# A change to a kernel

A Trainium2 kernel in raw Bass for eight cores. Each change is traced through the code before it is run; then its result is given, and at the end why.

## The inputs

From the reference program:

~~~python
D_MODEL = 1024
BATCH = 32
SEQ = 2048
DEPTH = 1
DEC_BATCH = 8
DEC_SEQ = 2048
PAST_LEN = 128
MLA_HEADS = 8
QK_NOPE = 128
QK_ROPE = 64
QK_HEAD = QK_NOPE + QK_ROPE
V_HEAD = 128
Q_LORA = 256
KV_LORA = 256
ROPE_THETA = 10000.0
Q_BLOCK = 128
CONV_DIM = 512
CONV_WIDTH = 31
D_FF = 4 * D_MODEL
EPS = 1e-6
IN_COLS = Q_LORA + KV_LORA + QK_ROPE + 2 * CONV_DIM + 2 * D_MODEL
SPLITS = [Q_LORA, Q_LORA + KV_LORA, Q_LORA + KV_LORA + QK_ROPE, Q_LORA + KV_LORA + QK_ROPE + 2 * CONV_DIM]
kernel_name = "gated_mla_conformer_encoder"
def setup_inputs(seed: int = 0) -> dict:
    key = jax.random.key(seed)
    ks = jax.random.split(key, 20)
    def w(k, shape, fan_in):
        return jax.random.normal(k, shape, jnp.float32) * (fan_in ** -0.5)
    def gain(k, shape):
        return 1.0 + 0.05 * jax.random.normal(k, shape, jnp.float32)
    def bias(k, shape):
        return 0.01 * jax.random.normal(k, shape, jnp.float32)
    L = DEPTH
    return {
        "x_prompt": jax.random.normal(ks[0], (BATCH, SEQ, D_MODEL), jnp.float32),
        "x_sample": jax.random.normal(ks[1], (DEC_BATCH, DEC_SEQ, D_MODEL), jnp.float32),
        "g_mix": gain(ks[2], (L, D_MODEL)),
        "w_in": w(ks[3], (L, D_MODEL, IN_COLS), D_MODEL),
        "g_q_lat": gain(ks[4], (L, Q_LORA)),
        "w_uq": w(ks[5], (L, Q_LORA, MLA_HEADS * QK_HEAD), Q_LORA),
        "g_kv_lat": gain(ks[6], (L, KV_LORA)),
        "w_ukv": w(ks[7], (L, KV_LORA, MLA_HEADS * (QK_NOPE + V_HEAD)), KV_LORA),
        "g_qk_q": gain(ks[8], (L, QK_HEAD)),
        "g_qk_k": gain(ks[9], (L, QK_HEAD)),
        "w_o_attn": w(ks[10], (L, MLA_HEADS * V_HEAD, D_MODEL), MLA_HEADS * V_HEAD),
        "w_dw": w(ks[11], (L, CONV_WIDTH, 1, CONV_DIM), CONV_WIDTH),
        "b_dw": bias(ks[12], (L, CONV_DIM)),
        "g_conv_ln": gain(ks[13], (L, CONV_DIM)),
        "b_conv_ln": bias(ks[14], (L, CONV_DIM)),
        "w_o_conv": w(ks[15], (L, CONV_DIM, D_MODEL), CONV_DIM),
        "w_out": w(ks[16], (L, D_MODEL, D_MODEL), D_MODEL),
        "g_ffn": gain(ks[17], (L, D_MODEL)),
        "w_ff1": w(ks[18], (L, D_MODEL, D_FF), D_MODEL),
        "w_ff2": w(ks[19], (L, D_FF, D_MODEL), D_FF),
    }
~~~

## The kernel

This version passes the check below. Parts that the changes do not touch are left out, as marked.

~~~python
import numpy as np
from contextlib import ExitStack
import concourse.bass as bass
import concourse.mybir as mybir
from concourse.bass_utils import run_bass_kernel_spmd
F32 = mybir.dt.float32
BF16 = mybir.dt.bfloat16
AF = mybir.ActivationFunctionType
ALU = mybir.AluOpType
D = 1024
H = 8
QKH = 192
# ... lines 13 to 19 left out
QB = 512
VS = 130
# ... lines 22 to 25 left out
class Op:
    __slots__ = ("eng", "fn", "waits", "sig", "sigval", "dma_key", "dma_val")
class Sched:
    ENGS = ("pe", "act", "dve", "pool", "sp")
    def __init__(self, nc, es, tag):
        self.nc = nc
        self.es = es
        self.tag = tag
        self.streams = {e: [] for e in self.ENGS}
        self.recs = {}
        self.dma_cnt = {}
        self.nops = 0
# ... lines 38 to 58 left out
    def _scan(self, reg, is_write, deps, eng=None):
        name, lo, hi, p0, p1 = reg
        rr = name == "psum"
        for r in self.recs.get(name, ()):
            if r[0] < hi and lo < r[1] and r[2] < p1 and p0 < r[3]:
                if is_write or r[5] or (rr and r[4].eng != eng):
                    kind = "raw" if (r[5] and not is_write) else "other"
                    prev = deps.get(r[4])
# ... lines 67 to 78 left out
    def add(self, eng, fn, reads=(), writes=(), dma_key=None):
# ... lines 80 to 94 left out
        for p, kind in deps.items():
            if p.dma_key is not None:
                waits.append(("dma", p.dma_key, 16 * self.dma_cnt[p.dma_key]))
# ... lines 98 to 107 left out
        if dma_key is not None:
            self.dma_cnt[dma_key] = self.dma_cnt.get(dma_key, 0) + 1
# ... lines 110 to 120 left out
        reads = [in_]
# ... lines 122 to 125 left out
        writes = [out] + ([accum] if accum is not None else [])
# ... lines 127 to 135 left out
        reads = [in0]
# ... lines 137 to 149 left out
        reads = [in0, in1]
# ... lines 151 to 154 left out
    def copy(self, eng, out, in_):
        if eng == "act":
            self.add("act", lambda e: e.activation(out=out, in_=in_, func=AF.Copy), reads=[in_], writes=[out])
        else:
            self.add(eng, lambda e: e.tensor_copy(out=out, in_=in_), reads=[in_], writes=[out])
    def memset(self, eng, out, val):
        self.add(eng, lambda e: e.memset(out, val), writes=[out])
    def dma(self, out, in_, key, reads=(), writes=(), slow=False, eng="sp"):
        kw = {"allow_slow_non_contiguous": True} if slow else {}
        self.add(eng, lambda e: e.dma_start(out=out, in_=in_, **kw), reads=reads, writes=writes, dma_key=key)
    def final_wait(self):
# ... lines 166 to 172 left out
        op.waits = [("dma", k, 16 * c) for k, c in self.dma_cnt.items()]
        self.streams["sp"].append(op)
    def emit(self):
# ... lines 176 to 187 left out
        def run(ename, eng):
            waited = {}
            for op in self.streams[ename]:
                for w in op.waits:
                    if w[0] == "dma":
# ... lines 193 to 196 left out
                    if val > waited.get(sid, 0):
# ... lines 198 to 206 left out
        with nc.Block() as block:
            @block.tensor
            def _(e):
                run("pe", e)
            @block.scalar
            def _(e):
                run("act", e)
            @block.vector
            def _(e):
                run("dve", e)
            @block.gpsimd
            def _(e):
                run("pool", e)
            @block.sync
            def _(e):
                run("sp", e)
class BufPool:
    def __init__(self, items):
        self.free = list(items)
    def get(self):
        assert self.free, "buffer pool exhausted (emission-order bug)"
        return self.free.pop(0)
    def put(self, x):
        self.free.append(x)
    def take(self, x):
# ... lines 232 to 234 left out
        raise AssertionError("requested buffer not free (emission-order bug)")
class WStream:
    def __init__(self, sch, ring, units):
        self.sch = sch
        self.ring = ring
        self.units = units
        self.R = ring.shape[1]
        self.freeslots = list(range(self.R))
        self.next_load = 0
        self.next_get = 0
        self.loaded = {}
    def pump(self):
        while self.freeslots and self.next_load < len(self.units):
            s = self.freeslots.pop(0)
            src, reg, ready = self.units[self.next_load]
            ready()
            n = src.shape[1]
            self.sch.dma(out=self.ring[:, s, 0:n], in_=src, key=("w", s), reads=[reg], writes=[self.ring[:, s, :]])
            self.loaded[self.next_load] = s
            self.next_load += 1
    def get(self):
        self.pump()
        i = self.next_get
        self.next_get += 1
        assert i in self.loaded, "weight ring too small for simultaneous units"
        s = self.loaded[i]
        return (i, self.ring[:, s, :])
    def done(self, h):
        s = self.loaded.pop(h[0])
        self.freeslots.append(s)
        self.pump()
UNITS = ([("Q1", 2048), ("A1", 2560), ("A20", 4096), ("A21", 4096), ("A3", 4096), ("UQ", 3072)]
         + [("M%d" % c, 3584) for c in range(8)] + [("O%d" % h, 4096) for h in range(2)]
         + [("F%d_%d" % (q, u), 4096) for q in range(2) for u in range(4)]
# ... lines 269 to 276 left out
class Flow:
    def __init__(self):
        self.T = 0.0
        self.heap = []
        self.flags = set()
        self.tick = None
# ... lines 283 to 288 left out
    def pop(self):
        assert self.heap, "nothing left to run (emission-order bug)"
# ... lines 291 to 294 left out
    def get(self, pool):
        while not pool.free:
            self.pop()
        return pool.get()
# ... lines 299 to 313 left out
    def merge(self, *streams):
        tot = [max(sum(c for c, _ in st), 1e-9) for st in streams]
# ... lines 316 to 331 left out
def build_program(nseq, S):
    NT = S // 128
    NB = S // QB
    NBLK = nseq * NB
    assert S % QB == 0
# ... lines 337 to 339 left out
    x_d = din("x", [nseq, S, D])
# ... lines 341 to 344 left out
    rope_d = din("rope", [128, 2, NT, 64])
    y_d = nc.dram_tensor("y", [nseq, S, D], F32, kind="ExternalOutput").ap()
    def scr(name, shape, dt=BF16):
        return nc.dram_tensor(name, list(shape), dt, kind="Internal").ap()
    sW = {n: scr("sW_" + n, [128, c]) for n, c in UNITS}
    sT = scr("sT", [2, 128, NT, 2, 64], F32)
    sK = [scr("sK%d" % p, [8, 128, S]) for p in range(2)]
    sV = [scr("sV%d" % p, [8, 128, NT * VS]) for p in range(2)]
    sU = [scr("sU%d" % p, [4, 128, S + 32]) for p in range(2)]
    sL = scr("sL", [NBLK, 128, 2 * QB])
    sX = scr("sX", [NBLK, 128, 8 * QB])
    def dreg(name, lo=0, hi=1):
        return ("dram_" + name, lo, hi, 0, 1)
    with ExitStack() as es:
# ... lines 359 to 361 left out
        SLOT = S + NT * VS + VS
        KTr = sb("KTr", [128, 2, S], BF16)
        kvr = sb("kvr", [128, 2, SLOT], BF16)
        rk = sb("rk", [128, 2, NT, 8], F32)
# ... lines 366 to 368 left out
        wuq = sb("wuq", [128, 3072], BF16)
        QTn = sb("QTn", [128, 8, QB], BF16)
        QTr = sb("QTr", [128, 8, QB], BF16)
# ... lines 372 to 380 left out
        W16 = sb("W16", [128, 4096 + 8 * 4 * VS], BF16)
# ... lines 382 to 405 left out
        Vst = W16[:, 4096:4096 + 8 * 4 * VS].rearrange("p (h t n) -> p h t n", h=8, n=VS)
# ... lines 407 to 409 left out
        prf = pring_v[:, :, :].rearrange("p a n -> p (a n)")
        tbq = prf[:, 0:1536]
        junkq = prf[:, 2048:2560]
        Kr = [kvr[:, p, 0:S] for p in range(2)]
        Vr = [kvr[:, p, S:S + NT * VS].rearrange("p (t n) -> p t n", n=VS) for p in range(2)]
        g_mix = cst[:, 0:8]
        g_ffn = cst[:, 8:16]
        g_ql = cst[:, 16:18]
        g_kvl = cst[:, 18:20]
        gqn = cst[:, 20:21]
        gkn = cst[:, 21:22]
        gln = cst[:, 22:26]
        bln = cst[:, 26:30]
        bdw = cst[:, 30:34]
        wdc = cst[:, 34:34 + 4 * CW].rearrange("p (i j) -> p i j", i=4)
        ss4 = st[:, 0:4]
        ssA4 = st[:, 8:12]
        ssQA = st[:, 16:24]
        sskpe = st[:, 24:28]
        ssk = st[:, 32:64].rearrange("p (t h) -> p t h", h=8)
        zk = st[:, 64:96].rearrange("p (t h) -> p t h", h=8)
        ssq = st[:, 96:128].rearrange("p (t h) -> p t h", h=8)
        rq = st[:, 160:192].rearrange("p (t h) -> p t h", h=8)
        lsum = st[:, 192:196]
        lssq = st[:, 196:200]
        lmean = st[:, 200:204]
        lmsq = st[:, 204:208]
        lvar = st[:, 208:212]
        rcp = st[:, 240:248].rearrange("p (a t) -> p a t", a=2)
        rs4 = st[:, 256:260]
        rsA4 = st[:, 264:268]
        rsQA = st[:, 272:280]
        lrs = st[:, 288:292]
        sch = Sched(nc, es, "m")
        pbank = [psum[:, i, :] for i in range(8)]
        pa = BufPool(pbank[0:5])
        pf = BufPool(pbank[5:8])
        pring = BufPool([pring_v[:, i, :] for i in range(8)])
        def wu(n):
            return (sW[n], dreg("W_" + n, 0, 4096), lambda: prep_upto(last_piece[n]))
        units = []
# ... lines 451 to 458 stand in the diff
            if i + NB < NBLK:
                units += uA[0:4]
            if i > 0:
                units += uF
            if i + NB < NBLK:
                units += uA[4:]
# ... lines 465 to 470 stand in the diff
        for name, c in UNITS:
            for c0 in range(0, c, 1024):
                pieces.append((name, c, c0, min(1024, c - c0)))
        NI, NO = len(stg_in), len(stg_out)
        prep_pos = [0]
        def prep_load(p):
# ... lines 477 to 489 stand in the diff
        def prep_upto(p):
            while prep_pos[0] - 2 < p and prep_pos[0] <= len(pieces):
                prep()
        def prep_all():
            prep_upto(len(pieces))
        def prep():
            p = prep_pos[0]
            prep_pos[0] += 1
            LK = NI - 1
            if p < len(pieces):
                if p == 0:
                    for k in range(LK):
                        prep_load(k)
                prep_cast(p)
            if 0 <= p - 1 < len(pieces):
                prep_store(p - 1)
            if p < len(pieces) and p + LK < len(pieces):
                prep_load(p + LK)
        sch.dma(out=xa[:, 0, :], in_=x_d[0, 0:128, :], key=("xa", 0), writes=[xa[:, 0, :]])
        sch.dma(out=xa[:, 1, :], in_=x_d[0, 128:256, :], key=("xa", 1), writes=[xa[:, 1, :]])
        sch.dma(out=cst[:], in_=gpk, key="cst", writes=[cst[:]])
        sch.memset("pool", mhalf[:], -0.5)
        sch.memset("pool", ident[:], 0.0)
        sch.add("pool", lambda e: e.affine_select(out=ident[:], in_=ident[:], compare_op=ALU.not_equal, fill=1.0,
                                                  base=0, pattern=[[-1, 128]], channel_multiplier=1),
                reads=[ident[:]], writes=[ident[:]])
        sch.memset("pool", identf[:], 0.0)
# ... lines 517 to 525 stand in the diff
            sch.dma(out=sU[p][:, :, 0:16].rearrange("i p n -> p i n"), in_=zv, key="uz",
                    reads=[krd[:]], writes=[dreg("U%d" % p, 0, 16)])
            sch.dma(out=sU[p][:, :, S + 16:S + 32].rearrange("i p n -> p i n"), in_=zv, key="uz",
                    reads=[krd[:]], writes=[dreg("U%d" % p, S + 16, S + 32)])
        sch.ts("dve", cst[:, 34:34 + 4 * CW], cst[:, 34:34 + 4 * CW], 0.5, ALU.mult)
        sch.ts("dve", cst[:, 22:30], cst[:, 22:30], 0.5, ALU.mult)
        tcs = gm[:, :, :].rearrange("p a n -> p (a n)")[:, 0:2 * NT * 64].rearrange("p (c t d) -> p c t d", c=2, d=64)
        tqk = x1buf[:, :, :].rearrange("p a n -> p (a n)")[:, 0:4 * NT * 64].rearrange("p (q t c d) -> p q t c d", q=2, c=2, d=64)
        gro = th[:, :, 0:64]
        sch.dma(out=tcs, in_=rope_d, key="tcs", writes=[gm[:]])
        for qi, gvec in enumerate((g_qk_q, g_qk_k)):
            sch.dma(out=gro[:, 2 * qi, :], in_=gvec[128:192].partition_broadcast(128), key="gro", writes=[th[:]])
            sch.dma(out=gro[:, 2 * qi + 1, 0:32], in_=gvec[160:192].partition_broadcast(128), key="gro", writes=[th[:]])
            sch.dma(out=gro[:, 2 * qi + 1, 32:64], in_=gvec[128:160].partition_broadcast(128), key="gro", writes=[th[:]])
        for qi in (1, 0):
            for cs in range(2):
                sch.tt("dve", tqk[:, qi, :, cs, :], tcs[:, cs, :, :],
                       gro[:, 2 * qi + cs:2 * qi + cs + 1, :].broadcast_to([128, NT, 64]), ALU.mult)
            sch.dma(out=sT[qi], in_=tqk[:, qi, :, :, :], key=("tqk", qi), reads=[x1buf[:]], writes=[dreg("T%d" % qi)])
        tbk = [latn[:, :, :].rearrange("p a n -> p (a n)"), latq[:, :, :].rearrange("p a n -> p (a n)")]
        M1 = 0.216
        T1 = 0.056
        fl = Flow()
        later = fl.later
        def gT(g, n):
            return g.rearrange("p (k o) -> p k o", o=1).broadcast_to([128, n, 128])
        def norm_chain(xin, ss, rs, t, dst, g, end=None):
            def a():
                sch.act(junk[:, :], xin, AF.Square, accum=ss[:, t:t + 1])
                later(1.5, b)
            def b():
                sch.rsqrt(rs[:, t:t + 1], ss[:, t:t + 1], 1.0 / D, EPS, mhalf[:, 0:1])
                later(1.3, c)
            def c():
                sch.ts("dve", xn[:, t % 2, :], xin, rs[:, t:t + 1], ALU.mult)
                later(1.3, d)
            def d():
                bT = fl.get(pf)
                bTb = bT.bitcast(BF16)
                for k in range(8):
                    sch.tr(bTb[:, k * 128:(k + 1) * 128], xn[:, t % 2, k * 128:(k + 1) * 128], ident[:])
                fl.T += 8 * T1
                later(0.2, lambda: e(bT, bTb))
            def e(bT, bTb):
                sch.tt("dve", dst[:, :, t * 128:(t + 1) * 128], bTb.rearrange("p (k n) -> p k n", n=128), gT(g, 8), ALU.mult)
                pf.put(bT)
                if end is not None:
                    end()
            a()
        def xa_load(j, t):
            if j == 0 and t < 2:
                return
            s, b = divmod(j, NB)
            r0 = b * QB + t * 128
            sch.dma(out=xa[:, t % 2, :], in_=x_d[s, r0:r0 + 128, :], key=("xa", t % 2), writes=[xa[:, t % 2, :]])
        def norm_A(j):
            out = []
            def first():
                xa_load(j, 0)
                xa_load(j, 1)
            for t in range(4):
                def end(t=t):
                    fl.flags.add(("nt", j, t))
                    if t < 2:
                        xa_load(j, t + 2)
                    if t == 3:
                        sch.dma(out=sX[j], in_=xTA[:, :, :].rearrange("p k n -> p (k n)"), key="sx",
                                reads=[xTA[:]], writes=[dreg("X%d" % j)])
                        fl.flags.add(("nA", j))
                def go(t=t, end=end):
                    if t >= 2:
                        fl.need(("nt", j, t - 2))
# ... lines 598 to 604 stand in the diff
            L = []
            z = {}
            def begin():
                fl.need(("nA", j))
                sch.dma(out=tabsK[:], in_=sT[1][:, b * 4:(b + 1) * 4, :, :], key="tabk", reads=[dreg("T1")], writes=[tabsK[:]])
                z["q"] = W.get()
                z["a"] = W.get()
                z["bky"] = fl.get(pf)
            L.append((0.0, begin))
            def lat1(t):
                bk = z[t] = fl.get(pf)
                w = z["q"][1]
                for k in range(8):
                    sch.mm(bk[:, 0:256], xTA[:, k, t * 128:(t + 1) * 128], w[:, k * 256:(k + 1) * 256], k == 0, k == 7)
            def lat2(t):
                bk = z[t]
                bky = z["bky"]
                w = z["a"][1]
                for k in range(8):
                    sch.mm(bk[:, 256:512], xTA[:, k, t * 128:(t + 1) * 128], w[:, k * 320:k * 320 + 256], k == 0, k == 7)
                for k in range(8):
                    sch.mm(bky[:, t * 64:(t + 1) * 64], xTA[:, k, t * 128:(t + 1) * 128], w[:, k * 320 + 256:(k + 1) * 320], k == 0, k == 7)
                if t == 3:
                    W.done(z["q"])
                    W.done(z["a"])
                later(5.2 * M1 + 0.2, lambda: lat3(t))
            def lat3(t):
                bk = z[t]
                sch.act(junk[:, 0:256], bk[:, 0:256], AF.Square, accum=ssQA[:, 2 * t:2 * t + 1])
                sch.act(junk[:, 256:512], bk[:, 256:512], AF.Square, accum=ssQA[:, 2 * t + 1:2 * t + 2])
                sch.act(junk[:, 512:576], z["bky"][:, t * 64:(t + 1) * 64], AF.Square, accum=sskpe[:, t:t + 1])
                later(1.2, lambda: lat4(t))
            def lat4(t):
                sch.rsqrt(rsQA[:, 2 * t:2 * t + 2], ssQA[:, 2 * t:2 * t + 2], 1.0 / KVL, EPS, mhalf[:, 0:2])
                later(1.3, lambda: lat5(t))
            def lat5(t):
                bk = z[t]
                sch.ts("dve", latq[:, t, :], bk[:, 0:256], rsQA[:, 2 * t:2 * t + 1], ALU.mult)
                sch.ts("dve", latn[:, t, :], bk[:, 256:512], rsQA[:, 2 * t + 1:2 * t + 2], ALU.mult)
                pf.put(bk)
# ... lines 645 to 647 left out
            for t in range(4):
                L.append((4 * M1, lambda t=t: lat1(t)))
                L.append((5.2 * M1, lambda t=t: lat2(t)))
# ... lines 651 to 663 left out
            def conv_g(p):
                if p % 2 == 0:
                    z["c"] = W.get()
                w = z["c"][1]
                bg = fl.get(pf)
# ... lines 669 to 675 left out
            def conv_a(p):
                w = z["c"][1]
                ba = fl.get(pf)
                for k in range(8):
                    o = ((p % 2 * 2) * 8 + k) * 128
                    sch.mm(ba[:, :], w[:, o:o + 128], xTA[:, k, :], k == 0, k == 7)
                if p % 2 == 1:
                    W.done(z["c"])
                def ev():
                    sch.stt(ust[:, p, :], gsb[:, p % 2, :], 1.0, ba[:, :], ALU.add, ALU.mult)
                    pf.put(ba)
                    sch.dma(out=sU[par][p, :, 16 + tok0:16 + tok0 + QB], in_=ust[:, p, :], key=("us", p),
                            reads=[ust[:, p, :]], writes=[("dram_U%d" % par, 16 + tok0, 16 + tok0 + QB, p, p + 1)])
                    if p == 3:
                        fl.flags.add(("A1", j))
                later(8 * M1 + 0.2, ev)
            def lat_T(t):
                fl.need(("krope", j))
                bT = fl.get(pf)
                bTb = bT.bitcast(BF16)
                sch.tr(bTb[:, 0:128], latn[:, t, 0:128], ident[:])
                sch.tr(bTb[:, 128:256], latn[:, t, 128:256], ident[:])
                sch.tr(bTb[:, 256:384], latq[:, t, 0:128], ident[:])
                sch.tr(bTb[:, 384:512], latq[:, t, 128:256], ident[:])
                sch.tr(bTb[:, 512:640], krd[:, t, :], ident[:])
                c = slice(t * 128, (t + 1) * 128)
                def ev():
                    sch.tt("dve", latT[:, :, c], bTb[:, 0:256].rearrange("p (c n) -> p c n", n=128), gT(g_kvl, 2), ALU.mult)
                    sch.tt("dve", qlst[:, :, c], bTb[:, 256:512].rearrange("p (c n) -> p c n", n=128), gT(g_ql, 2), ALU.mult)
                    sch.copy("act", KTr[:, par, tok0 + t * 128:tok0 + (t + 1) * 128], bTb[:, 512:640])
                    pf.put(bT)
                    if t == 3:
                        sch.dma(out=sL[j], in_=qlst[:, :, :].rearrange("p c n -> p (c n)"), key="ql",
                                reads=[qlst[:]], writes=[dreg("L%d" % j)])
                        fl.flags.add(("latT", j))
                later(5 * T1 + 0.2, ev)
            for p in range(4):
                L.append((8 * M1, lambda p=p: conv_g(p)))
                if p >= 2:
                    L.append((5 * T1, lambda p=p: lat_T(2 * (p - 2))))
                L.append((8 * M1, lambda p=p: conv_a(p)))
# ... lines 717 to 723 stand in the diff
            z = {}
            L = []
            def begin():
                fl.need(("latT", j))
                sch.memset("pool", Vst[:, :, :, 128:VS], 1.0)
                z["kv"] = W.get()
            L.append((0.0, begin))
            def kv_k(t, hf):
                w = z["kv"][1]
                bk = fl.get(pf)
                for c in range(2):
                    sch.mm(bk[:, :], latT[:, c, t * 128:(t + 1) * 128],
                           w[:, c * 2048 + hf * 512:c * 2048 + (hf + 1) * 512], c == 0, c == 1)
                def ev():
                    for h in range(4):
                        sch.act(junk[:, h * 128:(h + 1) * 128], bk[:, h * 128:(h + 1) * 128], AF.Square,
                                accum=ssk[:, t, hf * 4 + h:hf * 4 + h + 1])
                    sch.copy("dve", tbk[t % 2][:, hf * 512:(hf + 1) * 512], bk[:, :])
                    pf.put(bk)
                    if hf == 1:
                        fl.flags.add(("k", j, t))
                later(2 * M1 + 0.2, ev)
            def kv_v(t, hf):
                w = z["kv"][1]
                bk = fl.get(pf)
                for c in range(2):
                    sch.mm(bk[:, :], latT[:, c, t * 128:(t + 1) * 128],
                           w[:, c * 2048 + 1024 + hf * 512:c * 2048 + 1024 + (hf + 1) * 512], c == 0, c == 1)
                if t == 3 and hf == 1:
                    W.done(z["kv"])
                def ev():
                    sch.copy("act", Vst[:, hf * 4:(hf + 1) * 4, t, 0:128], bk.rearrange("p (h n) -> p h n", n=128))
                    pf.put(bk)
                    if t == 3 and hf == 1:
                        sch.dma(out=sV[par][:, :, b * 4 * VS:(b + 1) * 4 * VS].rearrange("h p n -> p h n"),
                                in_=Vst.rearrange("p h t n -> p h (t n)"), key="vs",
                                reads=[Vst], writes=[dreg("V%d" % par, b, b + 1)])
                        fl.flags.add(("V", j))
                later(2 * M1 + 0.2, ev)
            def kv_back(t):
                fl.need(("k", j, t))
                bT = fl.get(pf)
# ... lines 766 to 768 left out
                def ev():
# ... lines 770 to 773 left out
                    if t == 3:
                        sch.dma(out=sK[par][:, :, tok0:tok0 + QB].rearrange("h p n -> p h n"), in_=Kst, key="ks",
                                reads=[Kst], writes=[dreg("K%d" % par, b, b + 1)])
                        fl.flags.add(("K", j))
                later(8 * T1 + 0.2, ev)
            for t in range(4):
                L.append((2 * M1, lambda t=t: kv_k(t, 0)))
                L.append((2 * M1, lambda t=t: kv_v(t, 0)))
                L.append((2 * M1, lambda t=t: kv_k(t, 1)))
                L.append((2 * M1, lambda t=t: kv_v(t, 1)))
                if t > 0:
                    L.append((8 * T1, lambda t=t: kv_back(t - 1)))
            L.append((8 * T1, lambda: kv_back(3)))
            return L
        def load_xTc(j):
            sch.dma(out=xTc[:, :, :].rearrange("p k n -> p (k n)"), in_=sX[j], key="xtc",
                    reads=[dreg("X%d" % j)], writes=[xTc[:]])
        def load_x1(j):
            s, b = divmod(j, NB)
            for t in range(4):
                r0 = b * QB + t * 128
                sch.dma(out=x1buf[:, t, :], in_=x_d[s, r0:r0 + 128, :], key=("x1", t), writes=[x1buf[:, t, :]])
        def stage_C(j, nxtA, nxtC):
            s, b = divmod(j, NB)
            tok0 = b * QB
            L = []
            z = {}
            nA_first, nA = norm_A(nxtA) if nxtA is not None else (None, [])
            for c in range(8):
                def ga(c=c):
                    z["w"] = W.get()
# ... lines 805 to 811 left out
                    bk = fl.get(pf)
# ... lines 813 to 818 left out
                def ao():
                    fl.need(("attn", j))
                    w = z["w"][1]
                    bk = fl.get(pf)
# ... lines 823 to 828 left out
                def gc():
                    w = z["w"][1]
                    bk = fl.get(pf)
# ... lines 832 to 837 left out
                def co(c=c):
                    fl.need(("uact", j))
                    w = z["w"][1]
                    bk = fl.get(pf)
                    for k in range(4):
                        sch.mm(bk[:, :], w[:, (8 + k) * 128:(9 + k) * 128], uact[:, k, :], k == 0, k == 3)
                    W.done(z["w"])
                    def ev():
                        sch.stt(mtmp[:, 1, :], gsb[:, 1, :], 1.0, bk[:, :], ALU.add, ALU.mult)
                        pf.put(bk)
                        later(0.9, ev2)
                    def ev2():
                        sch.tt("pool", mT[:, c, :], mtmp[:, 0, :], mtmp[:, 1, :], ALU.add)
                        if c == 7:
                            fl.flags.add(("mT", j))
                    later(4 * M1 + 0.2, ev)
                L += [(8 * M1, ga), (8 * M1, gc), (8 * M1, ao), (4 * M1, co)]
                if c >= 3 and nA:
                    L.append(nA.pop(0))
            L += nA
            def outp(t, hf):
                if t == 0 and hf == 0:
                    fl.need(("mT", j))
                    z["o"] = [W.get(), W.get()]
                bk = fl.get(pf)
                w = z["o"][hf][1]
                for k in range(8):
                    sch.mm(bk[:, :], mT[:, k, t * 128:(t + 1) * 128], w[:, k * 512:(k + 1) * 512], k == 0, k == 7)
                if t == 3 and hf == 1:
                    W.done(z["o"][0])
                    W.done(z["o"][1])
                def ev():
                    v = x1buf[:, t, hf * 512:(hf + 1) * 512]
                    sch.stt(v, bk[:, :], 0.5, v, ALU.mult, ALU.add)
                    pf.put(bk)
                    if hf == 1:
                        later(0.9, ev2)
                def ev2():
                    def end():
                        if t == 3:
                            fl.flags.add(("n2", j))
                    norm_chain(x1buf[:, t, :], ss4, rs4, t, xTc, g_ffn, end)
                later(8 * M1 + 0.2, ev)
            for t in range(4):
# ... lines 882 to 888 stand in the diff
                if m == 0:
                    if q == 0 and u == 0:
                        fl.need(("n2", j))
                    z["f"] = W.get()
                w = z["f"][1]
                bk = fl.get(pf)
                for k in range(8):
                    sch.mm(bk[:, :], w[:, k * 512 + m * 128:k * 512 + (m + 1) * 128], xTc[:, k, :], k == 0, k == 7)
                if m == 3:
                    W.done(z["f"])
                    if q == 1 and u == 3 and nxtC is not None:
                        load_xTc(nxtC)
                def ev():
                    if m % 2 == 0:
                        sch.act(mtmp[:, (m // 2) % 2, :], bk[:, :], AF.Relu)
                        sch.act(hT[:, u * 4 + m, :], mtmp[:, (m // 2) % 2, :], AF.Square)
                    else:
                        sch.act(mtmp[:, (m // 2) % 2, :], bk[:, :], AF.Relu)
                        sch.tt("pool", hT[:, u * 4 + m, :], mtmp[:, (m // 2) % 2, :], mtmp[:, (m // 2) % 2, :], ALU.mult)
                    pf.put(bk)
                    fl.flags.add(("h", j, q, u * 4 + m))
                later(8 * M1 + 0.2, ev)
            def ff2(q, hf, t, kk2):
                if hf == 0 and t == 0:
                    for k in range(8):
                        fl.need(("h", j, q, kk2 * 8 + k))
                if t == 0 and kk2 == 0:
                    z["g"] = [W.get(), W.get()]
                if kk2 == 0:
                    z["b"] = fl.get(pf)
                bk = z["b"]
                w = z["g"][kk2][1]
                for kk in range(8):
                    k = kk2 * 8 + kk
                    sch.mm(bk[:, :], hT[:, k, t * 128:(t + 1) * 128], w[:, kk * 512:(kk + 1) * 512], k == 0, k == 15)
                if kk2 == 0:
                    return
                if t == 3:
                    W.done(z["g"][0])
                    W.done(z["g"][1])
                def ev():
# ... lines 930 to 932 left out
                    if q == 1 and hf == 1:
                        r0 = tok0 + t * 128
                        sch.dma(out=y_d[s, r0:r0 + 128, :], in_=x1buf[:, t, :], key=("y", t), reads=[x1buf[:, t, :]])
# ... lines 936 to 938 left out
            for q in range(2):
                for u in range(4):
                    for m in range(4):
                        L.append((8 * M1, lambda q=q, u=u, m=m: ff1(q, u, m)))
                for hf in range(2):
                    for t in range(4):
                        for kk2 in range(2):
                            L.append((8 * M1, lambda q=q, hf=hf, t=t, kk2=kk2: ff2(q, hf, t, kk2)))
            return L
        def load_kv(s, h, slot):
            par = s % 2
            if h == 0:
                for b in range(NB):
                    fl.need(("K", s * NB + b))
                    fl.need(("V", s * NB + b))
            sch.dma(out=Kr[slot], in_=sK[par][h], key=("kv", slot), reads=[dreg("K%d" % par, 0, NB)], writes=[Kr[slot]])
            sch.dma(out=kvr[:, slot, S:S + NT * VS], in_=sV[par][h], key=("kv", slot),
                    reads=[dreg("V%d" % par, 0, NB)], writes=[kvr[:, slot, S:S + NT * VS]])
        def load_B(i):
            s, b = divmod(i, NB)
# ... lines 959 to 961 left out
            if b + 1 < NB:
                fl.need(("A1", i + 1))
            sch.dma(out=tabsQ[:], in_=sT[0][:, b * 4:(b + 1) * 4, :, :], key="tabq", reads=[dreg("T0")], writes=[tabsQ[:]])
            sch.dma(out=qlb[:, :, :].rearrange("p c n -> p (c n)"), in_=sL[i], key="qlb", reads=[dreg("L%d" % i)], writes=[qlb[:]])
            sch.dma(out=uwin[:], in_=sU[par][:, :, tok0:tok0 + QB + 32].rearrange("i p n -> p i n"), key="uwin",
                    reads=[("dram_U%d" % par, tok0, tok0 + QB + 32, 0, 4)], writes=[uwin[:]])
        def stage_B(i):
            s, b = divmod(i, NB)
            par = s % 2
            L = []
# ... lines 972 to 975 left out
            L.append((0.0, lambda: load_kv(s, 0, 0)))
# ... lines 977 to 987 left out
            def q1(t):
# ... lines 989 to 991 left out
                for j in range(3):
                    for c in range(2):
                        sch.mm(bq[j][:, :], qlb[:, c, t * 128:(t + 1) * 128],
                               wuq[:, c * 1536 + j * 512:c * 1536 + (j + 1) * 512], c == 0, c == 1)
# ... lines 996 to 1000 left out
                def b_():
                    sch.rsqrt(rq[:, t, :], ssq[:, t, :], 1.0 / QKH, EPS, mhalf[:, 0:8])
                    later(2.1, c_)
                def c_():
# ... lines 1005 to 1029 left out
                def e_(bT, bTb):
                    sch.ts("dve", QTn[:, :, t * 128:(t + 1) * 128], bTb.rearrange("p (h n) -> p h n", n=128), gqn, ALU.mult)
# ... lines 1032 to 1041 left out
                def g_(bT2, bT2b):
                    v = bT2b[:, 0:512].rearrange("p (h n) -> p h n", n=128)
                    q4 = QTr[:, :, t * 128:(t + 1) * 128].rearrange("p (a r) n -> p a r n", r=2)
                    sch.copy("act", q4[0:64, :, 0, :], v[0:64, :, :])
                    sch.copy("act", q4[64:128, :, 1, :], v[64:128, :, :])
# ... lines 1047 to 1049 left out
            for t in range(4):
                if t > 0:
                    L.append((0.0, lambda t=t: fl.need(("qs", i, t - 1))))
                L.append((6 * M1, lambda t=t: q1(t)))
                for _ in range(4):
                    L.append((QGAP, lambda: None))
            steps = [(h, kt) for h in range(H) for kt in range(NT)]
# ... lines 1057 to 1059 left out
            def qk(k):
# ... lines 1061 to 1063 left out
                bs = fl.get(pa)
                sch.mm(bs[:, :], Kr[h % 2][:, kt * 128:(kt + 1) * 128], QTn[:, h, :], True, False)
                sch.mm(bs[:, :], KTr[:, par, kt * 128:(kt + 1) * 128], QTr[:, h, :], False, True)
                p = pring.get()
# ... lines 1068 to 1073 left out
            def pv(k):
                fl.need(("e", i, k))
                h, kt = steps[k]
                if kt == 0:
                    acc[h] = (fl.get(pa), fl.get(pa))
                p = pslots.pop(k)
                V = Vr[h % 2]
                for t in range(4):
                    o = acc[h][t // 2]
                    lhsT = p[:, t * 128:(t + 1) * 128]
                    if kt == 0 and t % 2 == 0:
                        v = V[:, kt, 0:129]
                        vz = bass.AP(v.tensor, v.offset, [list(v.ap[0]), [(NT - kt) * VS, 2], [1, 129]])
                        sch.mm(o.rearrange("p (t n) -> p t n", n=256)[:, :, 0:129], lhsT, vz, True, False)
                    else:
                        c0 = (t % 2) * 256
                        sch.mm(o[:, c0:c0 + 129], lhsT, V[:, kt, 0:129], False, kt == NT - 1 and t % 2 == 1)
                pring.put(p)
                if kt == NT - 1:
# ... lines 1093 to 1104 left out
            def head_T(h):
                if h >= 4 and i > 0:
                    fl.need(("mT", i - 1))
                bT = fl.get(pa)
# ... lines 1109 to 1112 left out
                def ev():
                    sch.copy("act", attnT[:, (8 * i + h) % 12, :], bTb[:, 0:512])
# ... lines 1115 to 1118 left out
            def ln(t):
# ... lines 1120 to 1122 left out
                def a():
                    bk = fl.get(pa)
# ... lines 1125 to 1128 left out
                def b_(bk):
                    sch.act(lnT[:, i2, :], bk[:, :], AF.Identity, accum=lsum[:, c1])
                    sch.act(lnT[:, i2, :], bk[:, :], AF.Square, accum=lssq[:, c1])
                    later(1.7, lambda: c_(bk))
                def c_(bk):
# ... lines 1134 to 1143 left out
                def e_():
                    bT = fl.get(pa)
# ... lines 1146 to 1154 left out
                        sch.act(th[:, k, :], bTb[:, k * 128:(k + 1) * 128], AF.Tanh, scale=gln[:, k:k + 1], bias=bln[:, k:k + 1])
                        sch.ts("dve", cacc[:, k, c], bTb[:, k * 128:(k + 1) * 128], gln[:, k:k + 1], ALU.mult, bln[:, k:k + 1], ALU.add)
                    pa.put(bT)
                    later(1.5, g_)
                def g_():
                    sch.stt(uact[:, :, c], th[:, :, :], 1.0, cacc[:, :, c], ALU.add, ALU.mult)
                    fl.flags.add(("ln", i, t))
                    if t == 3:
                        fl.flags.add(("uact", i))
                a()
            n = len(steps)
            ln_at = {}
            for t in range(4):
                ln_at.setdefault((H - 2) * NT + LA + 1 + t * (NT // 3), []).append(t)
            conv_end = (H - 2) * NT
            def step(k):
                if k < n:
                    qk(k)
                if k - LA >= 0:
                    pv(k - LA)
                conv_emit(-(-len(conv_ops) * (k + 1) // conv_end))
                if (k - LA) % NT == 1 and k - LA >= 0 and (k - LA) // NT + 1 < H:
                    h = (k - LA) // NT
                    load_kv(s, h + 1, (h + 1) % 2)
                for t in ln_at.get(k, ()):
                    if t == 0 and i == 0:
                        prep_all()
                    if t == 0 and i > 0:
                        fl.need(("mT", i - 1))
                    ln(t)
                if k == (H - 1) * NT and i + 1 < NBLK:
                    load_B(i + 1)
            for k in range(n + LA):
                c = (2 * M1 if k < n else 0) + (4 * 0.057 if k >= LA else 0)
                L.append((c, lambda k=k: step(k)))
            return L
        QGAP = 1.6
        pt = [0.0, 0.3]
        def tick():
            pt[0] += pt[1]
# ... lines 1195 to 1225 stand in the diff
            F = []
# ... lines 1227 to 1235 stand in the diff
                fl.tick = None
                load_xTc(0)
        fl.flush()
        sch.final_wait()
        sch.emit()
        nops = sch.nops
    return nc, nops
def rope_tables(S):
    inv_freq = (1.0 / (np.float32(10000.0) ** (np.arange(0, 64, 2, dtype=np.float32) / np.float32(64)))).astype(np.float32)
    pos = np.arange(S, dtype=np.float32)
    ang = pos[:, None] * inv_freq[None, :]
    ang = np.concatenate([ang, ang], axis=-1).astype(np.float32)
    cos = np.cos(ang).astype(np.float32)
    sin = np.sin(ang).astype(np.float32)
    sin_s = sin.copy()
    sin_s[:, 0:32] = -sin_s[:, 0:32]
    return cos, sin_s
def _tiles(a, c0, n):
    k = a.shape[0] // 128
    return a.reshape(k, 128, a.shape[1])[:, :, c0:c0 + n].transpose(1, 0, 2)
def pack_weights(w):
    wi, wff1, wff2 = w["w_in"], w["w_ff1"], w["w_ff2"]
    P = {}
    P["Q1"] = _tiles(wi, 0, 256)
    P["A1"] = _tiles(wi, 256, 320)
    for u in range(2):
        P["A2%d" % u] = np.concatenate([_tiles(wi, 576 + g * 512 + (u * 2 + j) * 128, 128)
                                        for j in range(2) for g in range(2)], axis=1)
    kv = w["w_ukv"].reshape(2, 128, 8, 2, 128)
    P["A3"] = kv.transpose(1, 0, 3, 2, 4)
    P["UQ"] = _tiles(w["w_uq"], 0, 1536)
    for c in range(8):
        P["M%d" % c] = np.concatenate([_tiles(w["w_o_attn"], c * 128, 128), _tiles(w["w_o_conv"], c * 128, 128),
                                       _tiles(wi, 1600 + c * 128, 128), _tiles(wi, 2624 + c * 128, 128)], axis=1)
    for h in range(2):
        P["O%d" % h] = _tiles(w["w_out"], h * 512, 512)
    for q in range(2):
        for u in range(4):
            P["F%d_%d" % (q, u)] = _tiles(wff1, (q * 4 + u) * 512, 512)
# ... lines 1275 to 1277 left out
    return np.concatenate([np.ascontiguousarray(P[n], dtype=np.float32).reshape(-1) for n, _ in UNITS])
# ... lines 1279 to 1287 left out
def kernel(**inputs):
    xp = np.asarray(inputs["x_prompt"], dtype=np.float32)
    xs = np.asarray(inputs["x_sample"], dtype=np.float32)
    S = xp.shape[1]
# ... lines 1292 to 1295 left out
    key = (nseq, S)
    if key not in _PROG:
        _PROG[key] = build_program(nseq, S)[0]
    nc = _PROG[key]
# ... lines 1300 to 1302 left out
    NT = S // 128
    cos, sin_s = rope_tables(S)
    rope = np.ascontiguousarray(np.stack([cos, sin_s]).reshape(2, NT, 128, 64).transpose(2, 0, 1, 3))
# ... lines 1306 to 1312 left out
~~~

## The check

Each version is built for the chip and then run in the instruction-level simulator with its race detector on. The run must end, and the outputs must be finite and agree with the reference within bounds. A version can fail by a data race, a semaphore race, a deadlock, NaN or inf, wrong values, a read of memory that it has not written, or a refusal by the build. The simulator fills memory that was never written with NaN and refuses most reads of bytes that still belong to an earlier tile. The race detector takes semaphore waits and drains, with what follows from them, as order. Queue order serves between TensorE's matmuls and transposes, except in the row-tile case below; on another engine it does not order a compute instruction's write after an earlier compute instruction's read, whatever the distance. It also counts as data races, when nothing orders them, two engines on one PSUM bank and 32-partition quadrant, reads included; two matmuls from different row tiles of one tiling mode into one bank and quadrant; and two Pool instructions in which different Q7 cores both read or both write the same 16 partitions, the cores being counted from each operand's start partition. A wait on an engine's compute instruction covers its earlier compute instructions. Most reads of SBUF or PSUM bytes last written under another tensor's name are refused, padding included.

## Change 1, to the kernel above

~~~diff
--- before.py
+++ after.py
@@ -451,8 +451,6 @@
         uA = [wu(n) for n in ("Q1", "A1", "A20", "A21", "A3")]
         uC = ([wu("M%d" % c) for c in range(8)] + [wu("O0"), wu("O1")])
         uF = ([wu("%s%d_%d" % (f, q, u)) for q in range(2) for f in "FG" for u in range(4)])
-        for j in range(min(NB, NBLK)):
-            units += uA
         for i in range(NBLK + 1):
             if i > 0:
                 units += uC
@@ -465,6 +463,9 @@
         W = WStream(sch, wring, units)
         stg_in = [x1buf[:, k, :] for k in range(4)] + [xTc[:, 4 * k:4 * k + 4, :].rearrange("p k n -> p (k n)").bitcast(F32)
                                                         for k in range(2)]
+        kvf = [kvr[:, k, :] for k in range(2)]
+        home = {"Q1": prf[:, 0:2048], "A1": kvf[0][:, 0:2560], "A20": QTn[:, :, :].rearrange("p h n -> p (h n)"),
+                "A21": QTr[:, :, :].rearrange("p h n -> p (h n)"), "A3": kvf[1][:, 0:4096], "UQ": wuq[:]}
         stg_out = ([uact[:, 2 * k:2 * k + 2, :].rearrange("p k n -> p (k n)") for k in range(2)]
                    + [attnT[:, 8 + 2 * k:10 + 2 * k, :].rearrange("p k n -> p (k n)") for k in range(2)])
         pieces = []
@@ -477,13 +478,21 @@
             name, c, c0, n = pieces[p]
             src = wpk[UOFF[name]:UOFF[name] + 128 * c].rearrange("(p n) -> p n", n=c)[:, c0:c0 + n]
             sch.dma(out=stg_in[p % NI][:, 0:n], in_=src, key=("pi", p % NI), writes=[stg_in[p % NI]])
+        def prep_out(p):
+            name, c, c0, n = pieces[p]
+            if name in home:
+                return home[name][:, c0:c0 + n]
+            return stg_out[p % NO][:, 0:n]
         def prep_cast(p):
             n = pieces[p][3]
-            sch.copy("act" if p % 2 else "dve", stg_out[p % NO][:, 0:n], stg_in[p % NI][:, 0:n])
+            sch.copy("act" if p % 2 else "dve", prep_out(p), stg_in[p % NI][:, 0:n])
         def prep_store(p):
             name, c, c0, n = pieces[p]
-            sch.dma(out=sW[name][:, c0:c0 + n], in_=stg_out[p % NO][:, 0:n], key=("po", p % NO),
-                    reads=[stg_out[p % NO]], writes=[dreg("W_" + name, c0, c0 + n)])
+            if name == "UQ":
+                return
+            v = prep_out(p)
+            sch.dma(out=sW[name][:, c0:c0 + n], in_=v, key=("po", p % NO) if name not in home else "ph",
+                    reads=[v], writes=[dreg("W_" + name, c0, c0 + n)])
         last_piece = {}
         for p, (name, c, c0, n) in enumerate(pieces):
             last_piece[name] = p
@@ -517,9 +526,6 @@
         sch.add("pool", lambda e: e.affine_select(out=identf[:], in_=identf[:], compare_op=ALU.not_equal, fill=1.0,
                                                   base=0, pattern=[[-1, 128]], channel_multiplier=1),
                 reads=[identf[:]], writes=[identf[:]])
-        for p in range(2):
-            sch.memset("dve", kvr[:, p, S + NT * VS:SLOT], 0.0)
-        sch.memset("dve", QTr[:], 0.0)
         sch.memset("dve", krd[:], 0.0)
         for p in range(2):
             zv = krd[:, 0, 0:64].rearrange("p (i n) -> p i n", i=4)
@@ -598,7 +604,7 @@
                     norm_chain(xa[:, t % 2, :], ssA4, rsA4, t, xTA, g_mix, end)
                 out.append((8 * T1, go))
             return first, out
-        def stage_A1(j):
+        def stage_A1(j, W):
             s, b = divmod(j, NB)
             par = s % 2
             tok0 = b * QB
@@ -717,7 +723,7 @@
                 if p >= 2:
                     L.append((5 * T1, lambda p=p: lat_T(2 * (p - 2) + 1)))
             return L
-        def stage_A2(j):
+        def stage_A2(j, W):
             s, b = divmod(j, NB)
             par = s % 2
             tok0 = b * QB
@@ -882,7 +888,7 @@
                 L.append((8 * M1, lambda t=t: outp(t, 0)))
                 L.append((8 * M1, lambda t=t: outp(t, 1)))
             if nxtA is not None:
-                L += stage_A1(nxtA)
+                L += stage_A1(nxtA, W)
             else:
                 L.append((20.0, None))
             def ff1(q, u, m):
@@ -1195,31 +1201,45 @@
             while pt[0] >= 1.0:
                 pt[0] -= 1.0
                 prep()
-        for _ in range(17):
+        for _ in range(5):
             prep()
         fl.tick = tick
-        W.pump()
+        class Fixed:
+            def __init__(self):
+                self.order = ["Q1", "A1", "A20", "A21", "A3"]
+                self.k = 0
+            def get(self):
+                n = self.order[self.k % 5]
+                self.k += 1
+                return (n, home[n])
+            def done(self, h):
+                pass
+        Wf = Fixed()
         f0, l0 = norm_A(0)
         f0()
         for c_, fn_ in l0:
             fl.run(c_, fn_)
             fl.flush()
         for j in range(NB):
-            for c_, fn_ in stage_A1(j):
+            for c_, fn_ in stage_A1(j, Wf):
                 fl.run(c_, fn_)
             nx = []
             if j + 1 < NBLK:
                 f0, nx = norm_A(j + 1)
                 fl.need(("A1", j))
                 f0()
-            A2 = stage_A2(j)
+            A2 = stage_A2(j, Wf)
             for k, (c_, fn_) in enumerate(A2):
                 fl.run(c_, fn_)
                 if nx and k % 5 == 4:
                     fl.run(*nx.pop(0))
             for c_, fn_ in nx:
                 fl.run(c_, fn_)
-        sch.dma(out=wuq[:], in_=sW["UQ"], key="wuq", reads=[dreg("W_UQ", 0, 4096)], writes=[wuq[:]])
+        prep_upto(last_piece["UQ"])
+        for k in range(2):
+            sch.memset("dve", kvr[:, k, S + NT * VS:SLOT], 0.0)
+        sch.memset("dve", QTr[:], 0.0)
+        W.pump()
         load_B(0)
         for i in range(NBLK + 1):
             nA = i + NB if i + NB < NBLK else None
@@ -1227,9 +1247,9 @@
             if i > 0:
                 F += stage_C(i - 1, nA, i if i < NBLK else None)
             elif nA is not None:
-                F += stage_A1(nA)
+                F += stage_A1(nA, W)
             if nA is not None:
-                F += stage_A2(nA)
+                F += stage_A2(nA, W)
             fl.merge(stage_B(i) if i < NBLK else [], F)
             if i == 0:
                 prep_all()
~~~

### Trace

1. Hunks, in order.
 - `units` loses its NB leading copies of `uA`.
 - `home` maps Q1 to `prf`, A1 and A3 to the two `kvr` slots, A20 to QTn, A21 to QTr, UQ to `wuq`.
 - `prep_cast` writes home for those names. `prep_store` reads home under key "ph" and skips UQ.
 - The `kvr` pad and QTr memsets move behind the prologue.
 - `stage_A1` and `stage_A2` take W as a parameter, and stage C passes the ring W.
 - The driver does 5 preps instead of 17, has a `Fixed` weight source, and drops the initial `W.pump()` and the `wuq` load. It adds `prep_upto(last_piece["UQ"])`, the memsets and the pump.

2. Sizes. S = 2048 and NT = 16, so SLOT = 2048 + 2080 + 130 = 4258. A1 takes `kvf[0][:, 0:2560]` and A3 takes `kvf[1][:, 0:4096]`. The pad is 4128:4258, disjoint from both. QTn and QTr hold 8*512 = 4096 columns each, and `prf` holds 8*512 = 4096, of which Q1 uses 2048. All are bf16, as `W16` and the ring are. In bounds.

3. Does any prologue stage overwrite a home? Q1 must survive four blocks in `prf`. Stage B takes `pring` slots while stages A1 and A2 run merged with it, so `pring` cannot share bytes with their staging (`Kst`, `Vst`, `ust`, `xTA`) in the passing kernel. The same holds for QTn, QTr and `kvr`, which stage B keeps live through the merge. The printed users of `tbq`, `junkq` and `Kr` belong to stage B. Homes survive the prologue.

4. Ring order. With 5 sequences per core, NBLK = 20. At i = 0, `units` holds uA[0:4] and then uA[4:]. The driver calls `stage_A1(nA, W)` and `stage_A2(nA, W)`, five gets in the order Q1, A1, A20, A21, A3. At i = 1 it is uC, uA[0:4], uF, uA[4:], matching stage C, its inner `stage_A1(nxtA, W)`, the ff units and then A2. `Fixed.get` has period five, four gets in A1 and one in A2. Orders agree.

5. Key "ph" is shared by 17 stores (pieces 0 to 16). The Trainium skill's DMA page warns that two DMAs in flight on one semaphore can make an intermediate wait meaningless. Who waits on "ph"? The waiters are writers of homes (`memset` of QTr, stage B's QTn, `load_kv`, `pring`), the ring loads of `sW` and `final_wait`. All come after `prep_upto(last_piece["UQ"])`. After that call prep_pos is at least 21, so every "ph" store has been emitted, and the value `16 * self.dma_cnt` = 272 is the full total. Each home piece is cast once, so no cast waits on "ph". No partial count is waited on.

6. Moved memsets. The QTr memset follows A21's last matmul in emission, and `_scan` makes a write depend on earlier reads. The zero halves that `sch.copy("act", q4[0:64, ...])` does not fill are zeroed before `load_B(0)` and stage B. `vz` at kt = 0 steps 16*130 = 2080 from V's start and reaches column 4128, the pad, also zeroed by then. Closed by the two memset lines before `W.pump()`.

7. UQ: pieces 17, 18 and 19 cast straight into `wuq`, and the old load is gone. With `prep_upto(19)` all three are emitted before stage B reads. Nothing reads `sW["UQ"]` afterwards. Good.

8. Now the first reads of each home against the casts. Pieces: Q1 = 0,1; A1 = 2,3,4 (1024, 1024, 512); A20 = 5..8; A21 = 9..12; A3 = 13..16; UQ = 17..19. Five `prep()` calls cast 0..4, so Q1 and A1 are written. For A20, A21 and A3, what makes the cast precede the matmul? Formerly `WStream.pump` called `ready()`, which is `prep_upto(last_piece[n])`. `Fixed.get` only does `return (n, home[n])`. Nothing demands the pieces, and only `fl.tick`, at `pt[1]` = 0.3 piece per call, supplies them. Since `Sched` derives dependencies from what was emitted earlier, a matmul emitted before its cast gets no wait for it. The later cast merely waits behind that read.

9. Count ticks. The body of `run` is left out, so where tick is called is not printed. Take one call per `fl.run` item. norm_A(0) gives 4 items, `begin` 1, lat1/lat2 8: 13 items, 3.9, so 3 preps and pieces 5, 6, 7. conv(0) and conv(1) take two items each. `conv_a(0)` reads columns 0:1024 of A20, piece 5, ready. `conv_g(0)`'s line is left out. By the packing (j outer, g inner) its gate block is piece 6, ready. The p = 1 items (16th, 17th) have 15 and 16 ticks before them, so 4 preps, and piece 8 is present. A20 just holds.

10. A21: `conv_g(2)` is the 18th item. 17 or 18 ticks make 5.1 or 5.4, so 5 preps and casts up to piece 9. The gate block of A21 is columns 1024:2048, piece 10. It is cast at the sixth prep. The read of QTr there finds bytes nothing has written, because the QTr memset that used to fill them has also been moved later.

11. A3, independent of the left-out gate line: A1 has 1 + 8 + 8 + 4 = 21 items, so with norm_A 25 are done. A2's `begin` is 26 and `kv_k(0, 0)` is 27. The 26 ticks before it make 7.8, so 7 preps and pieces up to 11. `kv_k(0, 0)` reads `w[:, 0:512]` and `w[:, 2048:2560]`, pieces 13 and 15 in `kvr` slot 1. These are unwritten too. Under this pacing both reads fail.

12. Would another pacing save it? If tick also ran on every heap pop, norm_A(0) alone would add 16 calls and the casts would keep ahead. The printed lines do not exclude that. `tick` sits on Flow beside `run` and `merge`, and one call per item is the likelier reading. No printed line forces the casts early.

13. Weighing. The ring order, "ph" counts, pads and UQ hold. The fault met first is the block-0 A21 read from QTr before its cast, with A3 in `kvr` behind it. It is fixed by emission order, hence present on every schedule. Never-written bytes are NaN in the simulator. The forecast is a read of unwritten memory, with the hidden tick placement as the remaining doubt.

Verdict before the run: it reads memory that it has not written, or goes out of bounds (chance of passing: 33 in 100).

### Result

The version read memory that it had not written, or went out of bounds.

~~~text
RuntimeError: Attempt to read data for sbuf tensor QTr (id: 14) accessed memory that's uninitialized
~~~

## Trying a fix

Steps 8 and 10 found this fault: the uninitialized `QTr` in the message is A21's home, read before its pieces 9 to 12 are cast. A repair must restore the per-unit demand that `ready()` made; `Fixed.get` is the one place that serves all five units, A3 included.

~~~diff
--- before.py
+++ after.py
@@ -1212,4 +1212,5 @@
                 n = self.order[self.k % 5]
                 self.k += 1
+                prep_upto(last_piece[n])
                 return (n, home[n])
             def done(self, h):
~~~

`prep_upto(last_piece[n])` emits every cast of a unit before its handle is returned, so each matmul finds an earlier write to wait for: pieces up to 8, 12 and 16 for A20, A21 and A3. In later blocks it does nothing. Staging order and the "ph" total stay as they were. The remaining risk is an overlap of a home with a left-out staging view, or a semaphore race on "ph", that the first fault hid; both look less likely than a pass. Chance of passing: 82 in 100.

The patched version passed the check.

The pass confirms that forcing a unit's casts at its fetch suffices for all five units; the patched version was not run on a chip. It cures the fault and keeps the fixed homes. It gives up some of the `tick` spreading, since missing casts are emitted at the fetch. "must restore the per-unit demand" and "the one place" are false: `prep_upto(last_piece["A3"])` before the block loop would also serve. For "pieces 9 to 12", step 10's assumed pacing had piece 9 cast.

## Why change 1 failed

The rule is one of emission: `Sched` derives waits only from operations already added, so a producer emitted after its reader gives that reader no wait. It comes from the printed lines of `_scan` and `add`, parts of which are left out, and the check's rule on unwritten memory. Before the change, `WStream.pump` called `ready()` ahead of each ring load. A chip would be harmed too: by the code, the matmul would use whatever its weight buffer held and give wrong values in the convolution branch.

The trace in hindsight. Steps 8 and 10 decided it, and they hold: the fetch asked for no pieces, and A21 was the unit read too early. The counts in steps 9 to 11 rest on one tick per item, and those in steps 9 and 10 also on left-out lines around the gate matmul, as the trace said. The result settles that the pacing did not save A21; it does not prove one tick per item. The A3 shortfall of step 11 was not reached by the failing run. In the patched version `begin` of `stage_A2` fetches A3 through `Fixed.get`, which emits its casts up to piece 16 first.

To carry over. When a weight source with a readiness hook is replaced by fixed buffers, check that every write of a buffer is still emitted before the first read that needs it, at the fetch or anywhere earlier, because a scheduler that looks only at earlier operations adds no wait for a later write.
